# A change to a kernel

A Trainium2 kernel in Tile for eight cores. Each change is traced through the code before it is run; then its result is given, and at the end why.

## The inputs

From the reference program:

~~~python
D_MODEL = 2048
BATCH = 1
SEQ = 256
DEPTH = 2
MIX_WIDTH = D_MODEL
GLA_HEADS = 8
GLA_DV = (MIX_WIDTH // 2) // GLA_HEADS
GLA_DK = GLA_DV // 2
GLA_GATE_RANK = 16
GLA_GATE_TAU = 16.0
GLA_CHUNK = 64
SB_HEADS = 8
SB_DH = (MIX_WIDTH // 2) // SB_HEADS
SB_BLOCK = 128
D_FF = 4 * D_MODEL
EPS = 1e-6
COL_SIZES = (
    GLA_HEADS * GLA_DK,
    GLA_HEADS * GLA_DK,
    GLA_HEADS * GLA_DV,
    GLA_HEADS * GLA_DV,
    GLA_GATE_RANK,
    SB_HEADS * SB_DH,
    SB_HEADS * SB_DH,
    SB_HEADS * SB_DH,
)
D_IN = sum(COL_SIZES)
COL_SPLITS = tuple(int(v) for v in np.cumsum(COL_SIZES)[:-1])
kernel_name = "hybrid_gla_stickbreaking_parallel_heads"
_drawn_inputs = setup_float32
def setup_float32(seed: int = 0) -> dict:
    key = jax.random.key(0)
    ks = jax.random.split(key, 16)
    f32 = jnp.float32
    nrm = lambda k, shape, s: jax.random.normal(k, shape, f32) * s
    gain = lambda k, shape: 1.0 + 0.02 * jax.random.normal(k, shape, f32)
    return {
        "x": jax.random.normal(ks[0], (BATCH, SEQ, D_MODEL), f32),
        "attn_norm": gain(ks[1], (DEPTH, D_MODEL)),
        "w_in": nrm(ks[2], (DEPTH, D_MODEL, D_IN), D_MODEL ** -0.5),
        "w_gate_up": nrm(ks[3], (DEPTH, GLA_GATE_RANK, GLA_HEADS * GLA_DK), GLA_GATE_RANK ** -0.5),
        "b_gate": nrm(ks[4], (DEPTH, GLA_HEADS * GLA_DK), 0.1),
        "gla_out_norm": gain(ks[5], (DEPTH, GLA_DV)),
        "sb_q_norm": gain(ks[6], (DEPTH, SB_DH)),
        "sb_k_norm": gain(ks[7], (DEPTH, SB_DH)),
        "sb_out_norm": gain(ks[8], (DEPTH, SB_DH)),
        "w_o": nrm(ks[9], (DEPTH, MIX_WIDTH, D_MODEL), MIX_WIDTH ** -0.5),
        "mlp_norm": gain(ks[10], (DEPTH, D_MODEL)),
        "w_up": nrm(ks[11], (DEPTH, D_MODEL, D_FF), D_MODEL ** -0.5),
        "w_down": nrm(ks[12], (DEPTH, D_FF, D_MODEL), D_FF ** -0.5),
    }
def setup_float32(seed=0):
    import zlib
    import numpy as np
    out = dict(_drawn_inputs(seed))
    spreads = {}
    factors = {'b_gate': 2.973,
     'gla_out_norm': 6.064,
     'sb_q_norm': 7.746,
     'sb_k_norm': 8.0,
     'sb_out_norm': 3.82}
    for name, (base, spread) in spreads.items():
        noise = np.random.default_rng([zlib.crc32(name.encode()), seed]).standard_normal(out[name].shape)
        drawn = base * np.exp(spread * noise) if base else spread * noise
        out[name] = __import__('jax').numpy.asarray(drawn.astype(out[name].dtype))
    for name, factor in factors.items():
        out[name] = (out[name] * factor).astype(out[name].dtype)
    return out
def setup_inputs():
    return {k: jnp.asarray(v).astype(jnp.bfloat16) for k, v in setup_float32(0).items()}
~~~

## The kernel

This version passes the check below. Parts that the changes do not touch are left out, as marked.

~~~python
from contextlib import ExitStack
from concourse import bass, mybir
from concourse.replica_groups import get_cc_xor_peer_info
D, T, L = 2048, 256, 2
EPS = 1e-6
F32, BF, FH = mybir.dt.float32, mybir.dt.bfloat16, mybir.dt.float16
AF = mybir.ActivationFunctionType
ALU = mybir.AluOpType
GROUPS = [list(range(8))]
CORES = ("core_a", "core_b", "hbm")
H = 128
OWN = ("hbm", "core_a", "core_b")
def blk(r):
    return 4 * (r % 2) + r // 2
def rank_of(b):
    return 2 * (b % 4) + b // 4
def input_shard_spec():
    return {
        "x": (None, None, "hbm"),
        "attn_norm": (None, "hbm"),
        "w_in": (None, "hbm", None),
        "w_gate_up": (None, None, CORES),
        "b_gate": (None, CORES),
        "w_o": (None, None, OWN),
        "mlp_norm": (None, OWN),
        "w_up": (None, None, CORES),
        "w_down": (None, CORES, None),
    }
def kernel(tc, ins, outs):
    nc = tc.nc
    V, S, G, PE, SP = nc.vector, nc.scalar, nc.gpsimd, nc.tensor, nc.sync
    out = outs[0]
    with ExitStack() as es:
        cst = es.enter_context(tc.sbuf_pool(name="cst", bufs=1))
# ... lines 35 to 40 left out
        jp = nc.s_assert_within(SP.partition_id() >> 1, 0, 3, skip_runtime_bounds_check_because=own)
        par = nc.s_assert_within(V.partition_id() & 1, 0, 1, skip_runtime_bounds_check_because=own)
        chain, pending, held = [], [], []
        def sync_dep(d, on, why):
            tc.add_manual_dep(
                d.ins, on.ins.name,
                mybir.DependencyInfo(mybir.DependencyClass.Sync, mybir.DependencyReason.DATA),
                reason=why,
            )
        def wdma(o, i, depth, anchor=None):
            d = SP.dma_start(out=o, in_=i)
            if anchor is not None:
                sync_dep(d, anchor, "the static schedule")
            if len(chain) >= depth:
                sync_dep(d, chain[-depth], "throttle")
            while held:
                sync_dep(d, held.pop(), "behind an exchange")
            chain.append(d)
        def later(o, i, name=None):
            pending.append((o, i, name))
        xin = wp.tile([128, 2, D // 2], BF, name="xin", tag="wdn3")
        xown = act.tile([128, 2, 256], BF, name="xown", tag="x1_1")
        xr = ins["x"][0].rearrange("(h p) d -> p h d", p=128)
        for h in range(2):
            SP.dma_start(out=xin[:, h], in_=xr[:, h])
        g0r = cst.tile([8, 128], BF, name="g0r")
        S.dma_start(out=g0r[:], in_=ins["attn_norm"][0].rearrange("(a p) -> a p", p=128))
        lrw = [cst.tile([128, 8, 16], BF, name=f"lrw{l}") for l in range(L)]
        w1, w_o = [None, None], [None, None]
        wup = [[None] * 4, [None] * 4]
        wdn = [[None] * 4, [None] * 4]
        def small():
            gnb = cst.tile([128, 3, 2], BF, name="gnb")
            SP.dma_start(out=gnb[:, 0], in_=ins["mlp_norm"][0].rearrange("(a p) -> p a", p=128))
            SP.dma_start(out=gnb[:, 1], in_=ins["mlp_norm"][1].rearrange("(a p) -> p a", p=128))
            hnb = cst.tile([128, 4, 2], BF, name="hnb")
            for i, n in enumerate(("gla_out_norm", "sb_out_norm", "sb_q_norm", "sb_k_norm")):
                SP.dma_start(out=hnb[:, i], in_=ins[n].rearrange("l p -> p l"))
            bgb = cst.tile([128, 2, 64], BF, name="bgb")
            bgs = ins["b_gate"]
            SP.dma_start(out=bgb[:], in_=bgs[:, :].rearrange("(o l) f -> o l f", o=1).broadcast_to([128, 2, 64]))
            wgu = cst.tile([16, 2, 64], BF, name="wgu")
            SP.dma_start(out=wgu[:], in_=ins["w_gate_up"].rearrange("l r f -> r l f"))
            return gnb, hnb, bgb, wgu
        def load_w1(l):
            put = later if l else (lambda o, i, name: wdma(o, i, 4))
            w1[l] = wp.tile([128, 8, 1536], BF, name="w1")
            wi = ins["w_in"][l].rearrange("(a p) f -> p a f", p=128)
            put(lrw[l][:], wi[:, :, 3072:3088], f"lr{l}")
            def pair(name, dst, base):
                n = 4 if l else 8
                for k in range(0, 8, n):
                    put(w1[l][:, k:k + n, dst:dst + 256], wi[:, k:k + n, bass.ds(jp * 256 + base, 256)], f"{name}{l}")
            pair("sq", 0, 3088)
            pair("sk", 256, 4112)
            if not l:
                first.append(small())
            for e in range(2):
                for i in range(2):
                    put(w1[l][:, :, 512 + 128 * e + 64 * i:576 + 128 * e + 64 * i],
                        wi[:, :, bass.ds(jp * 128 + (512 * i + 64 * e), 64)], f"qk{l}")
            pair("g", 768, 2048)
            pair("v", 1024, 1024)
            pair("sv", 1280, 5136)
        def load_wo(l):
            w_o[l] = wp.tile([128, 16, 256], BF, name="wo")
            wo = ins["w_o"][l].rearrange("(a p) f -> p a f", p=128)
            for j in range(4):
                later(w_o[l][:, 4 * j:4 * j + 4], wo[:, 4 * j:4 * j + 4], f"wo{l}")
        def load_up(l, j):
            wu = ins["w_up"][l].rearrange("(a p) f -> p a f", p=128)
            t = wup[l][j] = wp.tile([128, 16, 256], BF, name="wup", tag=f"wup{j}")
            for q in range(4):
                later(t[:, 4 * q:4 * q + 4], wu[:, 4 * q:4 * q + 4, 256 * j:256 * j + 256], f"up{l}{j}")
        def load_dn(l, j):
            wd = ins["w_down"][l].rearrange("(a p) f -> p a f", p=128)
            t = wdn[l][j] = wp.tile([128, 8, 512], BF, name="wdn", tag=f"wdn{j}")
            for q in range(4):
                later(t[:, 2 * q:2 * q + 2], wd[:, 2 * q:2 * q + 2, 512 * j:512 * j + 512], f"dn{l}{j}")
        first = []
        load_w1(0)
        gnb, hnb, bgb, wgu = first[0]
        for h in range(2):
            SP.dma_start(out=xown[:, h], in_=xr[:, h, bass.ds(jp * 256, 256)])
        gob = cst.tile([128, 2], BF, name="gob")
        SP.dma_start(out=gob[:], in_=ins["attn_norm"][1, bass.ds(jp * 256, 256)].rearrange("(a p) -> p a", p=128))
        warm = cst.tile([128, 128], BF, name="warm")
        V.memset(warm[:], 0.0)
        epsc = cst.tile([128, 1], F32, name="epsc")
        V.memset(epsc[:], EPS)
        onesf = cst.tile([128, 128], F32, name="onesf")
        G.memset(onesf[:], 1.0)
        def tri(name, dt, pattern, base, cm, op, fill_in, fill_out):
            a = cst.tile([128, 128], F32, name=name + "f")
            G.memset(a[:], fill_in)
            G.affine_select(out=a[:], in_=a[:], pattern=pattern, compare_op=op, fill=fill_out, base=base, channel_multiplier=cm)
            if dt == F32:
                return a
            b = cst.tile([128, 128], dt, name=name)
            G.tensor_copy(b[:], a[:])
            return b
        up_ = [[1, 128]]
        identf = tri("identf", F32, up_, 0, -1, ALU.is_equal, 1.0, 0.0)
        identb = cst.tile([128, 128], BF, name="identb")
# ... lines 145 to 151 left out
        nones = cst.tile([128, 128], FH, name="nones")
        G.memset(nones[:], -1.0)
        omean = cst.tile([128, 128], BF, name="omean")
        G.memset(omean[:], 1.0 / 128.0)
        ocol = cst.tile([128, 1], BF, name="ocol")
        G.memset(ocol[:], 1.0)
        g0 = cst.tile([128, 8], F32, name="g0")
        gn = cst.tile([128, 3, 2], F32, name="gn")
        G.tensor_copy(gn[:, 0:2], gnb[:, 0:2])
        G.tensor_copy(gn[:, 2], gob[:])
        hn = cst.tile([128, 4, 2], F32, name="hn")
        G.tensor_copy(hn[:, 0:2], hnb[:, 0:2])
        G.tensor_scalar(hn[:, 2], hnb[:, 2], float(128 ** -0.5), None, ALU.mult)
        G.tensor_copy(hn[:, 3], hnb[:, 3])
        bg = cst.tile([128, 2, 64], F32, name="bg")
        G.tensor_copy(bg[:], bgb[:])
        yg = [act.tile([128, 8, 258], FH, name=f"yg{h}") for h in range(2)]
        yh = [act.tile([128, 8, H], FH, name=f"yh{h}") for h in range(2)]
        bo1 = [act.tile([128, 2, 3, H], FH, name=f"bo1{h}") for h in range(2)]
        bo2 = [act.tile([128, 2, 4, H], FH, name=f"bo2{h}") for h in range(2)]
        rc1 = [act.tile([128, 3, H], FH, name=f"rc1{h}") for h in range(2)]
        rc2 = [act.tile([128, 4, H], FH, name=f"rc2{h}") for h in range(2)]
        sx = act.tile([128, 2], F32, name="sx")
        rx = act.tile([128, 2], F32, name="rx")
        mg = [act.tile([128, 8, 2, H], FH, name=f"mg{h}") for h in range(2)]
        y1 = [act.tile([128, 8, 258], FH, name=f"y1{h}") for h in range(2)]
        dg = [act.tile([128, 8, 256], BF, name=f"dg{h}") for h in range(2)]
        xres = [act.tile([128, 2, H], F32, name=f"xres{h}") for h in range(2)]
        kk = [act.tile([64, H], F32, name=f"kk{h}") for h in range(2)]
        kh = [act.tile([128, H], FH, name=f"kh{h}") for h in range(2)]
        vv = [act.tile([128, 256], FH, name=f"vv{h}") for h in range(2)]
        Qp = [act.tile([128, H], BF, name=f"Qp{h}") for h in range(2)]
        Kp = [act.tile([128, 4, H], BF, name=f"Kp{h}") for h in range(2)]
        la = [act.tile([128, 128], F32, name=f"la{h}") for h in range(2)]
# ... lines 186 to 190 left out
        def pst(tag, shape, dt=F32, bufs=1):
            return ps.tile(shape, dt, name="ps_" + tag, tag=tag, bufs=bufs)
        class Sched:
            def __init__(self):
                self.t, self.pe, self.ev, self.mm, self.chains = 0.0, 0.0, {}, 0, []
                self.block, self.load, self.last = 0, 15.5, None
            def now(self):
                return self.t + self.pe
            def set(self, name, delay):
                self.ev[name] = self.now() + delay
            def add(self, gen):
                self.chains.append([gen, 0, lambda: 0.0, len(self.chains)])
            def run(self):
                while self.chains:
                    if self.block == 0 and pending and self.t >= self.load:
                        o, i, name = pending.pop(0)
                        print("VT pump", name, round(self.t+8.7,1), round(self.load+8.7,1)); wdma(o, i, 4, self.last)
                        cost = 0.8
                        self.load = max(self.load + cost, self.t + cost - 0.5)
                        self.ev[name] = self.load + 2.0 if not any(p[2] == name for p in pending) else 1e9
                        continue
                    best, soon = None, None
                    for c in self.chains:
                        r = c[2]()
                        if r is None:
                            continue
                        if r <= self.t and (best is None or (c[1], c[3]) < (best[1], best[3])):
                            best = c
                        if soon is None or r < soon:
                            soon = r
                    if best is None:
                        if self.block == 0 and pending:
                            soon = self.load if soon is None else min(soon, self.load)
                        assert soon is not None, "schedule is stuck"
                        if soon - self.t > 0.7 and self.t > 5.0:
                            pw = pst("t", [128, 128], F32, 2)
                            for _ in range(int((soon - self.t) * 0.45 / 0.107)):
                                PE.matmul(pw[:], warm[:], warm[:], start=True, stop=True)
                        self.t = soon
                        continue
                    self.pe = 0.0
                    try:
                        rank, cond = next(best[0])
                    except StopIteration:
                        self.chains.remove(best)
                        self.t += self.pe
                        continue
                    self.t += self.pe
                    self.pe = 0.0
                    best[1], best[2] = rank, cond
        sch = Sched()
        def after(rank, delay):
            t = sch.now() + delay
            return rank, lambda: t
        def wait(rank, *names):
            return rank, lambda: None if any(sch.ev.get(n, 1e9) == 1e9 for n in names) else max(sch.ev[n] for n in names)
        def slot(rank):
            return rank, lambda: 0.0 if sch.mm < 4 else None
        def mm(o, l_, r_, **kw):
            n = 1
            for s in r_.shape[1:]:
                n *= s
            sch.pe += max(n, 64) / (1950.0 if sch.t > 16 else 1200.0)
            sch.last = PE.matmul(o, l_, r_, **kw)
        def tr(o, i, ident):
            sch.pe += 128 / 1950.0
            sch.last = PE.transpose(o, i, ident)
        def bcast(h, dst, src, pat, kind, name, prod, delay):
            with tc.collective(replica_groups=GROUPS, shared_outs=[dst], sems=1, alternate_barrier_sems=True, stream=f"s{h}") as cc:
                (recv,) = cc.sems
                inc = cc.remote_dma_broadcast_einops(dst, src, remote_sem=recv, **{kind: pat})
                cc.wait_inc(recv, inc, acquire=[dst])
            sch.set(name, delay + 2.4); print("VT send", name, round(sch.now()+8.7,1))
            sch.load = max(sch.load, sch.now() + delay) + 1.5
            sch.block -= 1
            held.append(prod)
        def swap(stream, dst, src, name, delay):
            with tc.collective(replica_groups=GROUPS, shared_outs=[dst], sems=1, alternate_barrier_sems=True, stream=stream) as cc:
                (recv,) = cc.sems
                for arm in tc.SwitchCoreId([mybir.EngineType.Pool], n=128):
                    to = get_cc_xor_peer_info(arm.logical, 1, node_id_4=arm.node_id_4)
                    cc.remote_dma(dst, src(arm.logical & 1), remote_sem=recv, pid=to.peer_pid,
                                  routing_id=to.peer_routing_id, dma_engine_mask=to.peer_dma_mask)
                    inc = bin(to.peer_dma_mask).count("1")
                cc.wait_inc(recv, inc, acquire=[dst])
            sch.set(name, delay + 2.3); print("VT send", name, round(sch.now()+8.7,1))
            sch.load = max(sch.load, sch.now() + delay) + 0.4
        RT, RO, RP, RM = 0, 1, 2, 3
        def rms_a(ssq, power, name):
            ln = tmp.tile([128, 1], F32, name="ln")
            S.activation(ln[:], ssq, AF.Ln, bias=epsc[:], scale=1.0 / D)
            r = act.tile([128, 1], F32, name=name)
            S.activation(r[:], ln[:], AF.Exp, scale=power)
            dg_ = act.tile([128, 128], F32, name=name + "d", tag="rd" + name[-1])
            V.tensor_scalar(dg_[:], identf[:], r[:], None, ALU.mult)
            return r, dg_
        def rms_b(dg_, name):
            pr = pst("t", [128, 128], F32, 2)
            mm(pr[:], onesf[:], dg_[:], start=True, stop=True)
            sch.pe += 0.2
            rb = act.tile([128, 128], F32, name=name + "b", tag=("rb" if name[1] != "m" else "rn") + name[-1])
            V.tensor_copy(rb[:], pr[:])
            return rb
        def row_sum(src):
            ssq = tmp.tile([128, 1], F32, name="ssq")
            V.reduce_sum(ssq[:], src[:, :, 256:258].bitcast(BF), axis=mybir.AxisListType.XY)
            return ssq
        r_in, st, x1s = [None, None], [None, None], [None, None]
        def xload(h):
            if h == 0:
                pt = pst("t", [128, 8], BF, 2)
                tr(pt[:], g0r[:], identb[0:8, 0:8])
                V.tensor_copy(g0[:], pt[:])
            yield 0, lambda: 3.9 + 0.8 * h
            sq = tmp.tile([128, D // 2], BF, name="sqjunk", tag="part")
            S.activation(sq[:], xin[:, h], AF.Square, accum_out=sx[:, h:h + 1])
            for j in range(2):
                pt = pst("mm", [128, 4, 128], BF, 4)
                for i in range(4):
                    k = 4 * j + i
                    tr(pt[:, i], xin[:, h, 128 * k:128 * k + 128], identb[:])
                V.tensor_tensor(yh[h][:, 4 * j:4 * j + 4], pt[:], g0[:, 4 * j:4 * j + 4].unsqueeze(2).broadcast_to([128, 4, H]), ALU.mult)
                yield after(0, 0)
            sch.set(f"yh{h}0", 0.8)
            if h:
                load_wo(0)
                for j in range(4):
                    load_up(0, j)
                for j in range(4):
                    load_dn(0, j)
                swap("s0", rx[:], lambda b: sx[:], "rx", 1.0)
                yield wait(RT, "rx")
                ssq = tmp.tile([128, 2], F32, name="ssq2")
                V.tensor_tensor(ssq[:], sx[:], rx[:], ALU.add)
                for g in range(2):
                    r, dgm = rms_a(ssq[:, g:g + 1], -0.5, f"r0{g}")
                    r_in[g] = (r, dgm)
                yield after(RT, 1.0)
                for g in range(2):
                    r, dgm = r_in[g]
                    r_in[g] = (r, rms_b(dgm, f"r0{g}"))
                sch.set("rb0", 0.2)
            yield RM, lambda: 18.5
            pt = pst("t", [128, 2, 128], BF, 2)
            for i in range(2):
                tr(pt[:, i], xown[:, h, 128 * i:128 * i + 128], identb[:])
            V.tensor_copy(xres[h][:], pt[:])
        WEST = {"lr": 5.4, "sq": 7.0, "sk": 8.6, "qk": 12.4, "g": 13.9, "v": 15.4, "sv": 17.0}
        for n, t in WEST.items():
            sch.ev[f"{n}0"] = t
        def project(l, h):
            y = yh[h]
            if l:
                yield wait(RP, f"yg{h}{l}", "mg10")
                V.tensor_copy(y[:].rearrange("p (j a) t -> p j (a t)", j=4),
                              yg[h][:].rearrange("p (j b) f -> p j b f", b=2)[:, :, bass.ds(par, 1), 0:256])
                ssq = row_sum(yg[h])
                r, dgm = rms_a(ssq[:], -0.5, f"r1{h}")
                yield after(RP, 0.5)
            yield wait(RP, *([] if l else [f"yh{h}0"]), f"sq{l}")
            yield slot(RP)
            sch.mm += 1
            w = w1[l]
            p1 = pst("mm", [128, 2, 2, H], F32, 4)
            def heads(p, i, c, first):
                for e in range(2):
                    for k in range(8):
                        mm(p[:, e, i], w[:, k, c + 128 * e:c + 128 * e + 128], y[:, k], start=(first and e == 0 and k == 0), stop=(k == 7), skip_group_check=True)
                    if e == 0:
                        yield after(RP, 0)
            yield from heads(p1, 0, 0, True)
            yield wait(RP, f"sk{l}")
            yield from heads(p1, 1, 256, False)
            if l:
                rb = rms_b(dgm, f"r1{h}")
            else:
                yield wait(RP, "rb0")
                r, rb = r_in[h]
            rb4 = rb[:].unsqueeze(1).unsqueeze(1).broadcast_to([128, 2, 2, H])
            V.tensor_tensor(bo1[h][:, :, 0:2], p1[:], rb4, ALU.mult)
            sch.mm -= 1
            yield wait(RP, f"lr{l}")
            pl = pst("t", [16, H], F32, 2)
            for k in range(8):
# ... lines 375 to 377 left out
            swap(f"s{h}", rc1[h][:], lambda b: bo1[h][:, 1 - b], f"p1{h}{l}", 0.5)
            yield wait(RP, f"qk{l}")
            yield slot(RP)
            sch.mm += 1
            p2 = pst("mm", [128, 2, 2, H], F32, 4)
            yield from heads(p2, 0, 512, True)
            yield wait(RP, f"g{l}")
            yield from heads(p2, 1, 768, False)
            V.tensor_tensor(bo2[h][:, :, 0:2], p2[:], rb4, ALU.mult)
            sch.mm -= 1
            yield wait(RP, f"v{l}")
            yield slot(RP)
            sch.mm += 1
            p3 = pst("mm", [128, 2, 2, H], F32, 4)
            for i in range(2):
                if i:
                    yield wait(RP, f"sv{l}")
                for k in range(8):
                    mm(p3[:, i], y[:, k], w[:, k, 1024 + 256 * i:1280 + 256 * i], start=(k == 0 and i == 0), stop=(k == 7), skip_group_check=True)
# ... lines 397 to 404 left out
        def gla(l, h):
            nb = 1 + h
            yield wait(RT, f"p2{h}{l}", f"z{h}{l}", f"eq{h}{l}", *([f"gk{l}"] if h else []))
            eq, ek = eqs[h]
            K, psc = Kp[h], zss[h][:, 2:4]
            b2 = bo2[h][:, bass.ds(par, 1)]
            qs = tmp.tile([64, H], F32, name="qs")
# ... lines 412 to 425 left out
            sc = scs[h] = tmp.tile([128, 2, H], BF, name="sc")
# ... lines 427 to 429 left out
            gt = gts[h] = tmp.tile([128, H], F32, name="gt")
            V.tensor_tensor(gt[:], b2[:, :, 1], rc2[h][:, 1:2], ALU.add)
            sg = sgs[h] = tmp.tile([128, H], F32, name="sg")
# ... lines 433 to 435 left out
            if h == 0:
                e2 = tmp.tile([64, 1], F32, name="e2")
                V.tensor_tensor(e2[:], eq[:, 63:64], eq[:, 127:128], ALU.mult)
                V.scalar_tensor_tensor(Kp[1][0:64, 2, 0:64], kk[0][:, 0:64], e2[:], ek[:, 0:64], ALU.mult, ALU.mult)
                V.scalar_tensor_tensor(Kp[1][0:64, 2, 64:128], kk[0][:, 64:128], eq[:, 127:128], ek[:, 64:128], ALU.mult, ALU.mult)
                sch.set(f"gk{l}", 0)
            sch.set(f"sc{h}{l}", 0.6)
        def attn(l, h):
            nb = 1 + h
            yield wait(RT, f"p1{h}{l}", *([f"kh{l}"] if h else []))
            b1 = bo1[h][:, bass.ds(par, 1)]
            sqk = tmp.tile([128, 2, H], F32, name="sqk")
            V.tensor_tensor(sqk[:].unsqueeze(1), b1[:, :, 0:2], rc1[h][:, 0:2].unsqueeze(1), ALU.add)
            sq2 = tmp.tile([128, 2, H], BF, name="sq2")
            S.activation(sq2[:], sqk[:], AF.Square)
            lrs = tmp.tile([16, H], FH, name="lrs")
            V.tensor_tensor(lrs[:], b1[0:16, :, 2], rc1[h][0:16, 2:3], ALU.add)
# ... lines 453 to 457 left out
            rs = tmp.tile([128, 2, H], F32, name="rs")
            S.activation(rs[:], pss[:], AF.Ln, bias=epsc[:])
            S.activation(rs[:], rs[:], AF.Exp, scale=-0.5)
            zg = tmp.tile([128, 64], F32, name="zg")
            V.tensor_tensor(zg[:], pz_[:], bg[:, l], ALU.add)
            az = tmp.tile([128, 64], F32, name="az")
# ... lines 464 to 466 left out
            qh = tmp.tile([128, H], FH, name="qh")
# ... lines 468 to 477 left out
            sp = tmp.tile([128, 2, H], F32, name="sp")
# ... lines 479 to 481 left out
            sph = tmp.tile([128, 2, H], FH, name="sph")
# ... lines 483 to 491 left out
            eq = tmp.tile([64, H], F32, name="eq")
            ek = tmp.tile([64, H], F32, name="ek")
# ... lines 494 to 503 left out
            aw = tmp.tile([128, 2, H], FH, name="aw")
            S.activation(aw[:, 0:nb], pz[:, 0:nb], AF.Exp)
            yield after(RT, 0.3)
            yield wait(RT, f"sc{h}{l}")
            sc, gt, sg = scs[h], gts[h], sgs[h]
            po = zs[:, 0:2]
# ... lines 510 to 513 left out
            osq = tmp.tile([128, 2, H], BF, name="osq")
            S.activation(osq[:], po, AF.Square)
            pg = tmp.tile([128, H], F32, name="pg")
            V.scalar_tensor_tensor(pg[:], po[:, 0], hn[:, 0, l:l + 1], gt[:], ALU.mult, ALU.mult)
            yield after(RT, 0.6)
            sch.block += 1; print("VT blk", round(sch.now()+8.7,1))
            pso = pst("t", [128, 2, H], F32, 2)
            mm(pso[:], omean[:], osq[:], start=True, stop=True)
            ro = tmp.tile([128, 2, H], F32, name="ro", tag="rs")
            S.activation(ro[:], pso[:], AF.Ln, bias=epsc[:])
            V.scalar_tensor_tensor(ro[:, 0], sg[:], 2.0, ro[:, 0], ALU.mult, ALU.add)
            S.activation(ro[:], ro[:], AF.Exp, scale=-0.5)
            mx = tmp.tile([128, 2, H], FH, name="mx")
            V.tensor_tensor(mx[:, 0], pg[:], ro[:, 0], ALU.mult)
            last = V.scalar_tensor_tensor(mx[:, 1], po[:, 1], hn[:, 1, l:l + 1], ro[:, 1], ALU.mult, ALU.mult)
            bcast(h, mg[h][:], mx[:], "R p a f -> S p R a f", "repeat", f"mg{h}{l}", last, 2.0)
        def stats_send(h, x, gain, dst, name):
            sch.block += 1; print("VT blk", round(sch.now()+8.7,1))
            snd = tmp.tile([128, 258], FH, name="snd")
            xs = tmp.tile([128, 2, H], BF, name="xs")
            S.activation(xs[:], x[:], AF.Square)
            for a in range(2):
                V.tensor_scalar(snd[:, 128 * a:128 * a + 128], x[:, a], gain[:, a:a + 1], None, ALU.mult)
            yield after(RT, 1.0)
            pq = pst("t", [128, 1], F32, 2)
            for a in range(2):
                mm(pq[:], xs[:, a], ocol[:], start=(a == 0), stop=(a == 1))
            V.tensor_copy(snd[:, 256:257].bitcast(BF), pq[:])
            last = V.tensor_tensor(snd[:, 257:258].bitcast(BF), pq[:], snd[:, 256:257].bitcast(BF), ALU.subtract)
            bcast(h, dst[:], snd[:], "R p f -> S p R f", "repeat", name, last, 0.6)
        def outp(l, h):
            yield wait(RO, f"mg{h}{l}", f"wo{l}")
            yield slot(RO)
            sch.mm += 1
# ... lines 548 to 554 left out
            x1 = x1s[h] = act.tile([128, 2, H], F32, name=f"x1_{h}")
# ... lines 556 to 560 left out
        def mlpstat(l, h):
            yield wait(RT, f"y1{h}{l}")
            ssq = row_sum(y1[h])
            r, dgm = rms_a(ssq[:], -1.0, f"rm{h}")
            yield after(RT, 2.0)
            st[h] = (r, rms_b(dgm, f"rm{h}") if l == 0 else None)
            sch.set(f"st{h}{l}", 0.3)
        def mlp(l, h):
            yield wait(RM, f"y1{h}{l}")
            up = tmp.tile([128, 8, H], BF, name="up")
            for q in range(4):
                yield wait(RM, f"up{l}{q}")
                yield slot(RM)
                sch.mm += 1
# ... lines 575 to 584 left out
                rl = tmp.tile([128, 2, H], F32, name="rl")
# ... lines 586 to 589 left out
            if l == 0:
                pt = tmp.tile([128, 8, 256], BF, name="part")
                for j in range(8):
                    yield wait(RM, f"dn{l}{j // 2}")
                    yield slot(RM)
                    sch.mm += 1
                    if j == 7:
                        sch.block += 1; print("VT blk", round(sch.now()+8.7,1))
                    pm = pst("mm", [128, 256], F32, 4)
                    for m in range(2):
                        c = 256 * (j % 2) + 128 * m
                        for k in range(8):
                            mm(pm[:, 128 * m:128 * m + 128], wdn[l][j // 2][:, k, c:c + 128], up[:, k],
                               start=(k == 0 and m == 0), stop=(k == 7), skip_group_check=True)
                        if m == 0:
                            yield after(RM, 0)
# ... lines 606 to 615 left out
            for a in range(2):
                pt = tmp.tile([128, 8, 128], BF, name="partl", tag="part")
                for j in range(4):
                    yield wait(RM, f"dn{l}{j}")
                    yield slot(RM)
                    sch.mm += 1
                    pm = pst("mm", [128, 256], F32, 4)
                    w = wdn[l][j][:].rearrange("p k (s a f) -> p k s a f", s=2, a=2)
                    for k in range(8):
                        mm(pm[:], up[:, k], w[:, k, :, a], start=(k == 0), stop=(k == 7))
                        if k == 3:
                            yield after(RM, 0)
                    r0 = rank_of(2 * j)
                    last = (S.copy if j % 2 == 0 else V.tensor_copy)(pt[:, r0:r0 + 3:2], pm[:].rearrange("p (s f) -> p s f", s=2))
                    sch.mm -= 1
                    if j < 3:
                        yield after(RM, 0)
                sch.block += 1; print("VT blk", round(sch.now()+8.7,1))
                bcast(h, dgl(h, a), pt[:], "R p S f -> S p R f", "rearrange", f"dg{h}{l}{a}", last, 0.7)
                sch.add(fold_last(h, a))
                yield after(RM, 0)
        fgs = [None, None]
        def dgl(h, a):
            return dg[h][:].rearrange("p s f -> p (s f)")[:, 1024 * a:1024 * a + 1024].rearrange("p (s f) -> p s f", s=8)
        def fold_last(h, a):
            yield wait(RT, f"dg{h}1{a}", f"st{h}1")
            yield slot(RT)
            sch.mm += 1
            pf = pst("mm", [128, 128], F32, 4)
            for i in range(8):
                mm(pf[:], identb[:], dgl(h, a)[:, i], start=(i == 0), stop=(i == 7))
            px = pst("t", [128, 128], F32, 2)
            tr(px[:], x1s[h][:, a], identf[:])
            xt = tmp.tile([128, 128], F32, name="xt", tag="gt")
            S.copy(xt[:], px[:])
            fo = tmp.tile([128, 128], BF, name="fo")
            last = V.scalar_tensor_tensor(fo[:], pf[:], st[h][0][:], xt[:], ALU.mult, ALU.add)
            sch.mm -= 1
            if a == 0:
                fgs[h] = act.tile([128, 2, 8, 128], BF, name=f"fg{h}", tag=f"mg{h}")
            fg = fgs[h][:, a]
            sch.block += 1; print("VT blk", round(sch.now()+8.7,1))
            bcast(h, fg, fo[:], "R p f -> S p R f", "repeat", f"fg{h}{a}", last, 0.6)
            dst = out[0, 128 * h:128 * h + 128, :].rearrange("p (b j a f) -> p b j a f", b=2, j=4, a=2)
            src = fg.rearrange("p (j b) f -> p b j f", b=2)
            for b in range(2):
                SP.dma_start(out=dst[:, b, :, a], in_=src[:, b])
        def fold(l, h):
            yield wait(RT, f"dg{h}{l}", f"st{h}{l}")
            yield slot(RT)
            sch.mm += 1
# ... lines 667 to 670 left out
            if l == 0:
                t = tmp.tile([128, 2, H], F32, name="x2t", tag="rl")
                V.tensor_tensor(t[:], pf[:].rearrange("p (a t) -> p a t", a=2),
                                st[h][1][:].unsqueeze(1).broadcast_to([128, 2, H]), ALU.mult)
                V.tensor_tensor(xres[h][:], t[:], x1[:], ALU.add)
                sch.mm -= 1
                yield from stats_send(h, xres[h], gn[:, 2], yg[h], f"yg{h}1")
        for h in range(2):
            sch.add(xload(h))
        for l in range(L):
            for h in range(2):
                sch.add(project(l, h))
                sch.add(attn(l, h))
# ... lines 684 to 690 left out
~~~

## The check

Each version is built for the chip and then run in the instruction-level simulator with its race detector on. The run must end, and the outputs must be finite and agree with the reference within bounds. A version can fail by a data race, a semaphore race, a deadlock, NaN or inf, wrong values, a read of memory that it has not written, or a refusal by the build. The simulator fills memory that was never written with NaN and refuses most reads of bytes that still belong to an earlier tile. Tile gives a tile its slot at its first write; tiles of one tag take their slots in the order in which the code first writes them, while other ready work may be reordered; a deadlock over slots is found when the kernel is built.

## Change 1, to the kernel above

~~~diff
--- before.py
+++ after.py
@@ -56,8 +56,11 @@
             while held:
                 sync_dep(d, held.pop(), "behind an exchange")
             chain.append(d)
-        def later(o, i, name=None):
-            pending.append((o, i, name))
+        def later(o, i, name):
+            n = 1
+            for d in o.shape[1:]:
+                n *= d
+            pending.append((o, i, name, n * (1 if o.shape[-1] >= 256 else 2) * 0.79 / 1024))
         xin = wp.tile([128, 2, D // 2], BF, name="xin", tag="wdn3")
         xown = act.tile([128, 2, 256], BF, name="xown", tag="x1_1")
         xr = ins["x"][0].rearrange("(h p) d -> p h d", p=128)
@@ -71,37 +74,40 @@
         wdn = [[None] * 4, [None] * 4]
         def small():
             gnb = cst.tile([128, 3, 2], BF, name="gnb")
-            SP.dma_start(out=gnb[:, 0], in_=ins["mlp_norm"][0].rearrange("(a p) -> p a", p=128))
-            SP.dma_start(out=gnb[:, 1], in_=ins["mlp_norm"][1].rearrange("(a p) -> p a", p=128))
             hnb = cst.tile([128, 4, 2], BF, name="hnb")
+            bgb = cst.tile([128, 2, 64], BF, name="bgb")
+            wgu = cst.tile([16, 2, 64], BF, name="wgu")
+            gob = cst.tile([128, 2], BF, name="gob")
+            S.dma_start(out=wgu[:], in_=ins["w_gate_up"].rearrange("l r f -> r l f"))
+            bgs = ins["b_gate"]
+            later(bgb[:], bgs[:, :].rearrange("(o l) f -> o l f", o=1).broadcast_to([128, 2, 64]), "small")
             for i, n in enumerate(("gla_out_norm", "sb_out_norm", "sb_q_norm", "sb_k_norm")):
-                SP.dma_start(out=hnb[:, i], in_=ins[n].rearrange("l p -> p l"))
-            bgb = cst.tile([128, 2, 64], BF, name="bgb")
-            bgs = ins["b_gate"]
-            SP.dma_start(out=bgb[:], in_=bgs[:, :].rearrange("(o l) f -> o l f", o=1).broadcast_to([128, 2, 64]))
-            wgu = cst.tile([16, 2, 64], BF, name="wgu")
-            SP.dma_start(out=wgu[:], in_=ins["w_gate_up"].rearrange("l r f -> r l f"))
-            return gnb, hnb, bgb, wgu
+                later(hnb[:, i], ins[n].rearrange("l p -> p l"), "small")
+            later(gnb[:, 0], ins["mlp_norm"][0].rearrange("(a p) -> p a", p=128), "small")
+            later(gnb[:, 1], ins["mlp_norm"][1].rearrange("(a p) -> p a", p=128), "small")
+            for h in range(2):
+                later(xown[:, h], xr[:, h, bass.ds(jp * 256, 256)], "small")
+            later(gob[:], ins["attn_norm"][1, bass.ds(jp * 256, 256)].rearrange("(a p) -> p a", p=128), "small")
+            return gnb, hnb, bgb, wgu, gob
         def load_w1(l):
-            put = later if l else (lambda o, i, name: wdma(o, i, 4))
+            put = later if l else (lambda o, i, name: SP.dma_start(out=o, in_=i))
             w1[l] = wp.tile([128, 8, 1536], BF, name="w1")
             wi = ins["w_in"][l].rearrange("(a p) f -> p a f", p=128)
             put(lrw[l][:], wi[:, :, 3072:3088], f"lr{l}")
-            def pair(name, dst, base):
-                n = 4 if l else 8
+            def pair(put, name, dst, base, width=256):
+                n = 4
                 for k in range(0, 8, n):
-                    put(w1[l][:, k:k + n, dst:dst + 256], wi[:, k:k + n, bass.ds(jp * 256 + base, 256)], f"{name}{l}")
-            pair("sq", 0, 3088)
-            pair("sk", 256, 4112)
-            if not l:
-                first.append(small())
+                    put(w1[l][:, k:k + n, dst:dst + width], wi[:, k:k + n, bass.ds(jp * width + base, width)], f"{name}{l}")
+            pair(put, "sq", 0, 3088)
+            pair(put, "sk", 256, 4112)
             for e in range(2):
                 for i in range(2):
-                    put(w1[l][:, :, 512 + 128 * e + 64 * i:576 + 128 * e + 64 * i],
-                        wi[:, :, bass.ds(jp * 128 + (512 * i + 64 * e), 64)], f"qk{l}")
-            pair("g", 768, 2048)
-            pair("v", 1024, 1024)
-            pair("sv", 1280, 5136)
+                    later(w1[l][:, :, 512 + 128 * e + 64 * i:576 + 128 * e + 64 * i],
+                          wi[:, :, bass.ds(jp * 128 + (512 * i + 64 * e), 64)], f"qk{l}")
+            put = later
+            pair(later, "g", 768, 2048)
+            pair(later, "v", 1024, 1024)
+            pair(later, "sv", 1280, 5136)
         def load_wo(l):
             w_o[l] = wp.tile([128, 16, 256], BF, name="wo")
             wo = ins["w_o"][l].rearrange("(a p) f -> p a f", p=128)
@@ -117,13 +123,13 @@
             t = wdn[l][j] = wp.tile([128, 8, 512], BF, name="wdn", tag=f"wdn{j}")
             for q in range(4):
                 later(t[:, 2 * q:2 * q + 2], wd[:, 2 * q:2 * q + 2, 512 * j:512 * j + 512], f"dn{l}{j}")
-        first = []
         load_w1(0)
-        gnb, hnb, bgb, wgu = first[0]
-        for h in range(2):
-            SP.dma_start(out=xown[:, h], in_=xr[:, h, bass.ds(jp * 256, 256)])
-        gob = cst.tile([128, 2], BF, name="gob")
-        SP.dma_start(out=gob[:], in_=ins["attn_norm"][1, bass.ds(jp * 256, 256)].rearrange("(a p) -> p a", p=128))
+        gnb, hnb, bgb, wgu, gob = small()
+        load_wo(0)
+        for j in range(4):
+            load_up(0, j)
+        for j in range(4):
+            load_dn(0, j)
         warm = cst.tile([128, 128], BF, name="warm")
         V.memset(warm[:], 0.0)
         epsc = cst.tile([128, 1], F32, name="epsc")
@@ -157,14 +163,15 @@
         G.memset(ocol[:], 1.0)
         g0 = cst.tile([128, 8], F32, name="g0")
         gn = cst.tile([128, 3, 2], F32, name="gn")
-        G.tensor_copy(gn[:, 0:2], gnb[:, 0:2])
-        G.tensor_copy(gn[:, 2], gob[:])
         hn = cst.tile([128, 4, 2], F32, name="hn")
-        G.tensor_copy(hn[:, 0:2], hnb[:, 0:2])
-        G.tensor_scalar(hn[:, 2], hnb[:, 2], float(128 ** -0.5), None, ALU.mult)
-        G.tensor_copy(hn[:, 3], hnb[:, 3])
         bg = cst.tile([128, 2, 64], F32, name="bg")
-        G.tensor_copy(bg[:], bgb[:])
+        def small_copies():
+            G.tensor_copy(bg[:], bgb[:])
+            G.tensor_scalar(hn[:, 2], hnb[:, 2], float(128 ** -0.5), None, ALU.mult)
+            G.tensor_copy(hn[:, 3], hnb[:, 3])
+            G.tensor_copy(hn[:, 0:2], hnb[:, 0:2])
+            G.tensor_copy(gn[:, 0:2], gnb[:, 0:2])
+            G.tensor_copy(gn[:, 2], gob[:])
         yg = [act.tile([128, 8, 258], FH, name=f"yg{h}") for h in range(2)]
         yh = [act.tile([128, 8, H], FH, name=f"yh{h}") for h in range(2)]
         bo1 = [act.tile([128, 2, 3, H], FH, name=f"bo1{h}") for h in range(2)]
@@ -193,21 +200,23 @@
         class Sched:
             def __init__(self):
                 self.t, self.pe, self.ev, self.mm, self.chains = 0.0, 0.0, {}, 0, []
-                self.block, self.load, self.last = 0, 15.5, None
+                self.block, self.q, self.last = 0, 6.9, None
             def now(self):
                 return self.t + self.pe
             def set(self, name, delay):
                 self.ev[name] = self.now() + delay
             def add(self, gen):
                 self.chains.append([gen, 0, lambda: 0.0, len(self.chains)])
+            def dma(self, at, cost, lag):
+                self.q = max(self.q, at) + cost
+                return self.q + lag
             def run(self):
                 while self.chains:
-                    if self.block == 0 and pending and self.t >= self.load:
-                        o, i, name = pending.pop(0)
-                        print("VT pump", name, round(self.t+8.7,1), round(self.load+8.7,1)); wdma(o, i, 4, self.last)
-                        cost = 0.8
-                        self.load = max(self.load + cost, self.t + cost - 0.5)
-                        self.ev[name] = self.load + 2.0 if not any(p[2] == name for p in pending) else 1e9
+                    if self.block == 0 and pending and self.t >= self.q - 1.6:
+                        o, i, name, cost = pending.pop(0)
+                        print('VW', name, round(self.t+8.7,2), round(self.q+8.7,2)); wdma(o, i, 6, self.last)
+                        done = self.dma(self.t + 1.3, cost, 0.95)
+                        self.ev[name] = done if not any(p[2] == name for p in pending) else 1e9
                         continue
                     best, soon = None, None
                     for c in self.chains:
@@ -220,7 +229,7 @@
                             soon = r
                     if best is None:
                         if self.block == 0 and pending:
-                            soon = self.load if soon is None else min(soon, self.load)
+                            soon = self.q - 1.6 if soon is None else min(soon, self.q - 1.6)
                         assert soon is not None, "schedule is stuck"
                         if soon - self.t > 0.7 and self.t > 5.0:
                             pw = pst("t", [128, 128], F32, 2)
@@ -251,17 +260,20 @@
             for s in r_.shape[1:]:
                 n *= s
             sch.pe += max(n, 64) / (1950.0 if sch.t > 16 else 1200.0)
-            sch.last = PE.matmul(o, l_, r_, **kw)
+            sch.last = PE.matmul(o, l_, r_, **kw); print('VP', round(sch.now()-sch.pe*0+8.7,2), sch.last.ins.name)
         def tr(o, i, ident):
             sch.pe += 128 / 1950.0
-            sch.last = PE.transpose(o, i, ident)
+            sch.last = PE.transpose(o, i, ident); print('VP', round(sch.now()+8.7,2), sch.last.ins.name)
         def bcast(h, dst, src, pat, kind, name, prod, delay):
             with tc.collective(replica_groups=GROUPS, shared_outs=[dst], sems=1, alternate_barrier_sems=True, stream=f"s{h}") as cc:
                 (recv,) = cc.sems
                 inc = cc.remote_dma_broadcast_einops(dst, src, remote_sem=recv, **{kind: pat})
                 cc.wait_inc(recv, inc, acquire=[dst])
-            sch.set(name, delay + 2.4); print("VT send", name, round(sch.now()+8.7,1))
-            sch.load = max(sch.load, sch.now() + delay) + 1.5
+            n = 1
+            for d in src.shape[1:]:
+                n *= d
+            cost = 1.47 * n / (2048 if kind == "rearrange" else 256)
+            sch.ev[name] = (lambda r: (print('VX', name, round(sch.now()+8.7,2), round(r+8.7,2)), r)[1])(sch.dma(sch.now() + delay + 1.3, cost, 0.4))
             sch.block -= 1
             held.append(prod)
         def swap(stream, dst, src, name, delay):
@@ -273,8 +285,7 @@
                                   routing_id=to.peer_routing_id, dma_engine_mask=to.peer_dma_mask)
                     inc = bin(to.peer_dma_mask).count("1")
                 cc.wait_inc(recv, inc, acquire=[dst])
-            sch.set(name, delay + 2.3); print("VT send", name, round(sch.now()+8.7,1))
-            sch.load = max(sch.load, sch.now() + delay) + 0.4
+            sch.ev[name] = (lambda r: (print('VX', name, round(sch.now()+8.7,2), round(r+8.7,2)), r)[1])(sch.dma(sch.now() + delay + 1.3, 0.3, 0.4))
         RT, RO, RP, RM = 0, 1, 2, 3
         def rms_a(ssq, power, name):
             ln = tmp.tile([128, 1], F32, name="ln")
@@ -303,7 +314,7 @@
                 V.tensor_copy(g0[:], pt[:])
             yield 0, lambda: 3.9 + 0.8 * h
             sq = tmp.tile([128, D // 2], BF, name="sqjunk", tag="part")
-            S.activation(sq[:], xin[:, h], AF.Square, accum_out=sx[:, h:h + 1])
+            sqa = S.activation(sq[:], xin[:, h], AF.Square, accum_out=sx[:, h:h + 1])
             for j in range(2):
                 pt = pst("mm", [128, 4, 128], BF, 4)
                 for i in range(4):
@@ -313,12 +324,9 @@
                 yield after(0, 0)
             sch.set(f"yh{h}0", 0.8)
             if h:
-                load_wo(0)
-                for j in range(4):
-                    load_up(0, j)
-                for j in range(4):
-                    load_dn(0, j)
-                swap("s0", rx[:], lambda b: sx[:], "rx", 1.0)
+                swap("s0", rx[:], lambda b: sx[:], "rx", 0.5)
+                sch.block -= 1
+                held.append(sqa)
                 yield wait(RT, "rx")
                 ssq = tmp.tile([128, 2], F32, name="ssq2")
                 V.tensor_tensor(ssq[:], sx[:], rx[:], ALU.add)
@@ -330,12 +338,14 @@
                     r, dgm = r_in[g]
                     r_in[g] = (r, rms_b(dgm, f"r0{g}"))
                 sch.set("rb0", 0.2)
-            yield RM, lambda: 18.5
+            yield wait(RM, "small")
+            if h == 0:
+                small_copies()
             pt = pst("t", [128, 2, 128], BF, 2)
             for i in range(2):
                 tr(pt[:, i], xown[:, h, 128 * i:128 * i + 128], identb[:])
             V.tensor_copy(xres[h][:], pt[:])
-        WEST = {"lr": 5.4, "sq": 7.0, "sk": 8.6, "qk": 12.4, "g": 13.9, "v": 15.4, "sv": 17.0}
+        WEST = {"lr": 4.1, "sq": 6.2, "sk": 7.8}
         for n, t in WEST.items():
             sch.ev[f"{n}0"] = t
         def project(l, h):
@@ -516,7 +526,7 @@
             pg = tmp.tile([128, H], F32, name="pg")
             V.scalar_tensor_tensor(pg[:], po[:, 0], hn[:, 0, l:l + 1], gt[:], ALU.mult, ALU.mult)
             yield after(RT, 0.6)
-            sch.block += 1; print("VT blk", round(sch.now()+8.7,1))
+            sch.block += 1
             pso = pst("t", [128, 2, H], F32, 2)
             mm(pso[:], omean[:], osq[:], start=True, stop=True)
             ro = tmp.tile([128, 2, H], F32, name="ro", tag="rs")
@@ -528,7 +538,7 @@
             last = V.scalar_tensor_tensor(mx[:, 1], po[:, 1], hn[:, 1, l:l + 1], ro[:, 1], ALU.mult, ALU.mult)
             bcast(h, mg[h][:], mx[:], "R p a f -> S p R a f", "repeat", f"mg{h}{l}", last, 2.0)
         def stats_send(h, x, gain, dst, name):
-            sch.block += 1; print("VT blk", round(sch.now()+8.7,1))
+            sch.block += 1
             snd = tmp.tile([128, 258], FH, name="snd")
             xs = tmp.tile([128, 2, H], BF, name="xs")
             S.activation(xs[:], x[:], AF.Square)
@@ -594,7 +604,7 @@
                     yield slot(RM)
                     sch.mm += 1
                     if j == 7:
-                        sch.block += 1; print("VT blk", round(sch.now()+8.7,1))
+                        sch.block += 1
                     pm = pst("mm", [128, 256], F32, 4)
                     for m in range(2):
                         c = 256 * (j % 2) + 128 * m
@@ -630,7 +640,7 @@
                     sch.mm -= 1
                     if j < 3:
                         yield after(RM, 0)
-                sch.block += 1; print("VT blk", round(sch.now()+8.7,1))
+                sch.block += 1
                 bcast(h, dgl(h, a), pt[:], "R p S f -> S p R f", "rearrange", f"dg{h}{l}{a}", last, 0.7)
                 sch.add(fold_last(h, a))
                 yield after(RM, 0)
@@ -654,7 +664,7 @@
             if a == 0:
                 fgs[h] = act.tile([128, 2, 8, 128], BF, name=f"fg{h}", tag=f"mg{h}")
             fg = fgs[h][:, a]
-            sch.block += 1; print("VT blk", round(sch.now()+8.7,1))
+            sch.block += 1
             bcast(h, fg, fo[:], "R p f -> S p R f", "repeat", f"fg{h}{a}", last, 0.6)
             dst = out[0, 128 * h:128 * h + 128, :].rearrange("p (b j a f) -> p b j a f", b=2, j=4, a=2)
             src = fg.rearrange("p (j b) f -> p b j f", b=2)
@@ -677,6 +687,7 @@
                 yield from stats_send(h, xres[h], gn[:, 2], yg[h], f"yg{h}1")
         for h in range(2):
             sch.add(xload(h))
+        sch.block = 1
         for l in range(L):
             for h in range(2):
                 sch.add(project(l, h))
~~~

### Trace

1. Hunks in order.
- `later` requires a name and stores a fourth field, a cost.
- `small()` now queues `bgb`, `hnb`, `gnb`, `xown` and `gob` under "small". Only `wgu` is issued at once, on the Activation queue.
- `load_w1` issues lr, sq and sk directly when l=0 and queues qk, g, v and sv; pairs split k in two.
- `small()`, `load_wo`, `load_up` and `load_dn` for layer 0 move to setup.
- The copies into `bg`, `hn` and `gn` move into `small_copies()`.
- `Sched` replaces `load` with `q`, adds `dma`, and uses throttle depth 6.
- `mm` and `tr` gain prints. `bcast` and `swap` set events through `dma`.
- `xload` keeps `sqa`, releases `block` after the rx swap, waits on "small" at rank RM, and h=0 calls `small_copies()`.
- `WEST` shrinks to lr, sq and sk. Prints go away. `sch.block = 1` precedes the run.

2. Do the Python pieces hold together? Every `later` call passes a name: load_wo, load_up and load_dn use f-strings, `small` uses "small". The pump unpacks four fields, and `p[2]` is still the name. `put` in `load_w1` is a local used before and after its reassignment. `sqa` is the activation's return value, which `sync_dep` uses as `on.ins.name`, as for the other producers. `small()` reads `xown` and `xr`, both defined earlier. These close.

3. Does `block` balance? It starts at 1. The only unmatched decrement is the added `sch.block -= 1` after the rx swap in xload(1), giving 0. Each printed `block += 1` still precedes a `bcast`, which decrements. Part of fold and mlp is left out. Closed on the printed lines.

4. Could a queued weight load overwrite `xin` (tag wdn3) early? The dn03 entries are last in `pending`, and nothing is pumped until block is 0, which follows both halves' squares and transposes of `xin`. The writes of wdn3 are traced after those reads. Closed.

5. Who writes `bg`, `hn` and `gn` before their first read? Formerly the copies were traced in setup, before any chain ran. Now they are traced only when xload(0) resumes from `yield wait(RM, "small")`. The reader in attn is `V.tensor_tensor(zg[:], pz_[:], bg[:, l], ALU.add)`; attn's first wait is `wait(RT, f"p1{h}{l}", ...)`, with no "small" in it. So the question is which is traced first, and the scheduler's own numbers answer it.

6. Start of the run. xload(0) resumes at 3.9 and xload(1) at 4.7; each does 8 transposes at 128/1950 = 0.066, so xload(1) reaches the swap near 5.23. Then q = max(6.9, 5.23+0.5+1.3)+0.3 = 7.33, rx = 7.73, and block = 0. xload(0) is parked on "small", whose event is absent, so its condition is None.

7. The queue order is qk ×4, g ×2, v ×2, sv ×2, then ten small entries. The first ten cost 0.79 each: qk has 8·64 = 512, doubled to 1024; a pair piece has 4·256 = 1024. Pumping is allowed when t ≥ q−1.6.
- First pump at 5.73: q = 8.12.
- project(0,0) starts at 6.2 and runs groups of 8 matmuls, 8·128/1200 = 0.85 each. Ends are about 7.05, 7.9, 8.75 and 9.6, with qk pumped between; the last qk gives q ≈ 10.84 and qk0 ≈ 11.79.
- xload(1)'s rms_b brings t to about 10.2, with rb0 ≈ 10.4. g is pumped, q ≈ 12.48.
- project(0,1) takes one group to about 11.05. v's first piece gives q ≈ 13.27.
- project(0,0) runs the pl matmuls to about 11.9 and calls the p1 swap: q = max(13.27, 13.7)+0.3 = 14.0, so p100 ≈ 14.4. Lines 375 to 377 are left out and may shift this slightly.

8. From there, v's second piece gives q ≈ 14.85 near t = 12.76; sv's first gives q ≈ 15.69 near 13.6; sv's second gives q ≈ 16.55 near 14.46. The first small entry needs t ≥ 14.95. At t ≈ 14.46 attn(0,0) is ready at rank RT, which is 0 and beats everything.

9. When does "small" complete? Its entries cost 0.2 for bgb, 0.2 for each xown half, and about 0.003 for each narrow one. After the last, q is about 17.7, and with the 0.95 lag the event is about 18.65. Until gob is pumped the event is 1e9, which `wait` turns into None. Then the chain has rank RM, 3, the lowest, so other ready chains go before it.

10. Could attn be held beyond 18.65 before `zg`? Lines 453 to 457 are left out, and any yield there may add delay. They are unchanged, however, and the event name "small" did not exist before, so they cannot wait on it. A stage wait of about a microsecond puts `zg` near 15.5 to 16. The margin is over 2 units, plus the rank penalty. A drift in p1 also moves the queue, since both go through `q`, and small lies behind sv in any case.

11. Correction to a possible hope: Tile's dependencies do not save this. Tile tracks read-after-write from the traced access history, so a read of `bg` traced before its only writer, `G.tensor_copy(bg[:], bgb[:])`, has no producer to wait for. The later copy becomes a write after that read. `bg` has no slot or content at the read; its bytes are either never written (NaN) or not yet its own.

12. Remaining places. `pg` reads `hn[:, 0, l:l + 1]`, also without a "small" wait, but later than `zg`. `gn` is read in stats_send, well later. `wgu` is loaded directly before use. `xres` is written after the wait on "small". None comes before `bg`.

13. Forecast: the certain fault by the scheduler's arithmetic is attn(0,0) reading `bg` before `small_copies()` is traced. NaN downstream would be its consequence; the read of unwritten memory is met first.

Verdict before the run: it reads memory that it has not written, or goes out of bounds (chance of passing: 7 in 100).

### Result

The version read memory that it had not written, or went out of bounds.

~~~text
concourse.bass_interp.WorkerFailure: Worker process crashed during simulation: 1 (exit code 1), 4 (exit code 1), 7 (exit code 1), 8 (exit code 1)
Worker 1 raised RuntimeError: Attempt to read data for sbuf tensor bg_185 (id: 44) accessed memory that's uninitialized
(The other workers' errors are in this exception's `raised`, and on stderr.)
~~~

## Trying a fix

Steps 5 to 9 found it: the message's `bg_185` is `bg`, which `zg` reads before `small_copies()` is traced. The repair must order `attn` after those copies, not merely after "small", since RT would win a tie; a new event set behind them does so.

~~~diff
--- before.py
+++ after.py
@@ -339,5 +339,5 @@
                     r_in[g] = (r, rms_b(dgm, f"r0{g}"))
                 sch.set("rb0", 0.2)
-            yield wait(RM, "small")
+            yield wait(RT, "small")
             if h == 0:
                 small_copies()
@@ -346,4 +346,5 @@
                 tr(pt[:, i], xown[:, h, 128 * i:128 * i + 128], identb[:])
             V.tensor_copy(xres[h][:], pt[:])
+            sch.set(f"smallc{h}", 0.3)
         WEST = {"lr": 4.1, "sq": 6.2, "sk": 7.8}
         for n, t in WEST.items():
@@ -453,5 +454,5 @@
         def attn(l, h):
             nb = 1 + h
-            yield wait(RT, f"p1{h}{l}", *([f"kh{l}"] if h else []))
+            yield wait(RT, f"p1{h}{l}", f"smallc{h}", *([f"kh{l}"] if h else []))
             b1 = bo1[h][:, bass.ds(par, 1)]
             sqk = tmp.tile([128, 2, H], F32, name="sqk")
~~~

Each `attn` now starts after its `xload` has traced the copies and `xres`; `bg`, `hn` and `gn` are therefore written before every printed read. "small" depends only on the pump, and `block` is 0 while `attn` waits, so no cycle appears. Rank RT keeps the copies from being starved. The risk is the changed order of the chains: a left-out holder of a PSUM tile or a tmp slot could deadlock the build, or a second fault could show. Chance of passing: 79 in 100.

The patched version passed the check.

The run confirms that, with each `attn` held behind `smallc{h}`, the check passes; the patched version was not run on a chip. It cures the fault. The wait also covers `gn` and `xres`, more than `zg` needs, and by the scheduler's times gives up `attn(0,0)`'s start near 14.4. The RT hunk was not tested alone. In the forecast, "its `xload` has traced the copies" holds only for h=0: xload(0) traces them for both halves, and xload(1) sets `smallc1` after that because chains of equal rank go in order of their number. The forecast's "`block` is 0 while `attn` waits" is also not exact: `block` is 1 until the rx swap is traced. The code up to that swap needs neither "small" nor `attn`, so there is still no cycle.

## Why change 1 failed

Tile orders a read only behind writes already traced. A write traced later is ordered after the read instead. Before change 1 the copies into `bg`, `hn` and `gn` stood in setup, ahead of `sch.add(xload(h))` and of every other chain, so each read came after its writer whatever the scheduler's times were.

A chip would be harmed too: `zg` would use whatever bytes lay in `bg`, not `b_gate` (not run).

The trace in hindsight. The forecast was right. Step 5 decided it by setting attn's wait against the moved copies; steps 6 to 9 gave the order, and their figures recount: 7.33 and 7.73 after the rx swap, 14.4 for `p100`, about 16.55 after the last sv piece, about 18.65 for "small". Two side remarks are false, without bearing on the verdict. In step 2, `put` is not used after its reassignment, since the later calls pass `later` themselves. In step 1, `small()` does not move to setup: it already ran there, from `load_w1(0)`, and only its call left that function. Steps 7 and 10 lean on left-out lines (375 to 377 and 453 to 457). The result settles the doubt of step 10: no delay there let the copies precede the read. The later `hn` reads of step 12 had no wait on the copies either; the message does not show whether they too were traced before the copies. The patched version makes attn wait for `smallc{h}`, which covers them.

To carry over. When set-up copies move into a generator that resumes on an event, check that every read of their tiles is traced after the copies, through a wait on an event set behind them, directly or by way of another chain, or through a fixed tracing order, since Tile orders a read only behind writes traced before it.
